# A change to a kernel

A Trainium2 kernel in raw Bass. Each change is traced through the code before it is run; then its result is given, and at the end why.

## The inputs

From the reference program:

~~~python
D_MODEL = 1024
BATCH = 1
SEQ = 512
DEPTH = 1
DEC_BATCH = 1
DEC_SEQ = 64
PAST_LEN = 512
CHUNK = 64
HEAD_DIM = 64
SWA_HEADS = 8
SWA_KV_HEADS = 2
SWA_GROUP = SWA_HEADS // SWA_KV_HEADS
WINDOW = 128
WINDOW_CHUNKS = WINDOW // CHUNK
SB_HEADS = 8
SB_BLOCK = 128
N_BUCKETS = 32
MAX_DISTANCE = 128
D_FF = 4 * D_MODEL
EPS = 1e-6
NEG_INF = -1e30
SWA_Q = SWA_HEADS * HEAD_DIM
SWA_KV = SWA_KV_HEADS * HEAD_DIM
SB_W = SB_HEADS * HEAD_DIM
D_IN = SWA_Q + 2 * SWA_KV + 3 * SB_W + 2 * D_MODEL
SPLITS = (SWA_Q, SWA_Q + SWA_KV, SWA_Q + 2 * SWA_KV, SWA_Q + 2 * SWA_KV + SB_W,
          SWA_Q + 2 * SWA_KV + 2 * SB_W, SWA_Q + 2 * SWA_KV + 3 * SB_W)
kernel_name = "streaming_swa_sink_stickbreak_hybrid_step"
_drawn_inputs = setup_inputs
def setup_inputs(seed: int = 0) -> dict:
    key = jax.random.key(seed)
    ks = jax.random.split(key, 20)
    f = jnp.float32
    def nrm(k, shape, scale):
        return jax.random.normal(k, shape, f) * scale
    swa_cache = min(WINDOW, PAST_LEN)
    return {
        "x_prompt": nrm(ks[0], (BATCH, SEQ, D_MODEL), 1.0),
        "x_sample": nrm(ks[1], (DEC_BATCH, DEC_SEQ, D_MODEL), 1.0),
        "cache_swa_k": nrm(ks[2], (DEPTH, DEC_BATCH, swa_cache, SWA_KV_HEADS, HEAD_DIM), 1.0),
        "cache_swa_v": nrm(ks[3], (DEPTH, DEC_BATCH, swa_cache, SWA_KV_HEADS, HEAD_DIM), 1.0),
        "cache_sb_k": nrm(ks[4], (DEPTH, DEC_BATCH, PAST_LEN, SB_HEADS, HEAD_DIM), 1.0),
        "cache_sb_v": nrm(ks[5], (DEPTH, DEC_BATCH, PAST_LEN, SB_HEADS, HEAD_DIM), 1.0),
        "rel_bias_table": nrm(ks[6], (N_BUCKETS, SWA_HEADS), 0.1),
        "g_norm1": 1.0 + nrm(ks[7], (DEPTH, D_MODEL), 0.05),
        "w_in": nrm(ks[8], (DEPTH, D_MODEL, D_IN), D_MODEL ** -0.5),
        "swa_sinks": nrm(ks[9], (DEPTH, SWA_HEADS), 0.5),
        "w_proj_a": nrm(ks[10], (DEPTH, SWA_Q, D_MODEL), SWA_Q ** -0.5),
        "w_proj_b": nrm(ks[11], (DEPTH, SB_W, D_MODEL), SB_W ** -0.5),
        "w_out": nrm(ks[12], (DEPTH, D_MODEL, D_MODEL), D_MODEL ** -0.5),
        "g_norm2": 1.0 + nrm(ks[13], (DEPTH, D_MODEL), 0.05),
        "w_up": nrm(ks[14], (DEPTH, D_MODEL, D_FF), D_MODEL ** -0.5),
        "w_down": nrm(ks[15], (DEPTH, D_FF, D_MODEL), D_FF ** -0.5),
        "g_final": 1.0 + nrm(ks[16], (D_MODEL,), 0.05),
    }
def setup_inputs(seed=0):
    import zlib
    import numpy as np
    out = dict(_drawn_inputs(seed))
    spreads = {}
    factors = {'cache_sb_k': 2.857, 'rel_bias_table': 8.0, 'swa_sinks': 8.0}
    for name, (base, spread) in spreads.items():
        noise = np.random.default_rng([zlib.crc32(name.encode()), seed]).standard_normal(out[name].shape)
        drawn = base * np.exp(spread * noise) if base else spread * noise
        out[name] = __import__('jax').numpy.asarray(drawn.astype(out[name].dtype))
    for name, factor in factors.items():
        out[name] = (out[name] * factor).astype(out[name].dtype)
    return out
~~~

## The kernel

This version passes the check below. Parts that the changes do not touch are left out, as marked.

~~~python
from contextlib import ExitStack
import numpy as np
import concourse.bass as bass
from concourse import mybir
F32 = mybir.dt.float32
F32R = mybir.dt.float32r
BF16 = mybir.dt.bfloat16
I32 = mybir.dt.int32
ALU = mybir.AluOpType
ACT = mybir.ActivationFunctionType
P = 128
D = 1024
KT = D // P
SEQ, NEW = 512, 64
TOK = SEQ + NEW
HALF = TOK // 2
TT = SEQ // P
PAST, WIN, CH = 512, 128, 64
HD, SBH, SWH, KVH = 64, 8, 8, 2
# ... lines 20 to 22 left out
NEG = -1e30
SIGN = -2 ** 31
QKV = 18
QA, KA, VA, QB, KB, VB = 0, 4, 5, 6, 10, 14
GATES = QKV * P
NB, RELS = 32, 384
# ... lines 29 to 31 left out
def width(t):
    return P if t < TT else NEW
def build(nc, x_prompt, x_sample, cache_swa_k, cache_swa_v, cache_sb_k, cache_sb_v, rel_table, g1, w_in, sinks,
          w_pa, w_pb, w_out, g2, w_up, w_down, gf, consts, onehot, y_prompt, y_sample, p_swa_k, p_swa_v,
          p_sb_k, p_sb_v, s_swa_k, s_swa_v, s_sb_k, s_sb_v):
    with ExitStack() as ctx:
        def sem(name):
            return ctx.enter_context(nc.semaphore(name))
        base = -(-nc.sbuf_base // 64) * 64
        def at(name, shape, dt, off):
            return nc.alloc_sbuf_tensor_at(name, shape, dt, offset=base + off)
# ... lines 43 to 48 left out
        w_hi = keep("w_hi", [P, 4, KT, P], F32R)
        w_lo = keep("w_lo", [P, 4, KT, P], F32R)
        raw = keep("raw", [P, 2, KT, 2 * P])
        a_hi = keep("a_hi", [P, KT, TOK], F32R)
        a_lo = keep("a_lo", [P, KT, TOK], F32R)
        xoff = top[0]
        xT = keep("xT", [P, KT, TOK])
        rms = keep("rms", [P, TOK])
        ident = keep("ident", [P, P])
# ... lines 58 to 64 left out
        nsink = keep("nsink", [P, SWH])
# ... lines 66 to 74 left out
        def work(name, shape, off, dt=F32):
            return at(name, shape, dt, wk + off)
        qkvT = work("qkvT", [P, QKV, TOK], 0)
        sp_hi = work("sp_hi", [P, SBW], 32256, F32R)
        sp_lo = work("sp_lo", [P, SBW], 37888, F32R)
        oa_hi = work("oa_hi", [P, 4, TOK], 43520, F32R)
        oa_lo = work("oa_lo", [P, 4, TOK], 43520 + 9216, F32R)
        gate = work("gate", [P, KT, TOK], 43520)
        m_a = work("m_a", [P, KT, TOK], 61952)
        ob_hi = work("ob_hi", [P, 4, TOK], 80384, F32R)
        ob_lo = work("ob_lo", [P, 4, TOK], 80384 + 9216, F32R)
        sp = work("sp", [P, SBW], 8192)
        cV = work("cV", [P, 4, 512], 0)
        k_st = work("k_st", [P, SEQ], 0)
        q_st = work("q_st", [P, SEQ], 2048)
# ... lines 90 to 97 stand in the diff
        s_sw = work("s_sw", [P, 2, 2, 2 * P], 70144)
# ... lines 99 to 105 stand in the diff
        oneh = work("oneh", [NB, RELS], 97024)
        table = work("table", [NB, SWH], 99072)
        x_rows = work("x_rows", [P, TT + 1, D], 61952)
        junk = work("junk", [P, D], 82432)
        rrep = work("rrep", [P, TT + 1, P], 86528)
        cst = work("cst", [P, 448], 89088)
        grow = work("grow", [2 * KT, P], 99200)
# ... lines 113 to 120 left out
        gf_b = work("gf_b", [P, D], 73472)
        rrep2 = work("rrep2", [P, TT + 1, P], 77568)
        pan = ctx.enter_context(nc.psum_tensor("pan", [P, 2, 2, 512], F32))
        att = ctx.enter_context(nc.psum_tensor("att", [P, 4, 512], F32))
        x_spill = nc.dram_tensor("x_spill", [P, KT, TOK], F32, kind="Internal").ap()
        toep = nc.dram_tensor("toep", [SWH, P, RELS], F32, kind="Internal").ap()
        raw_in = [sem("raw_in0"), sem("raw_in1")]
        w_hi_ready, w_lo_ready = sem("w_hi_ready"), sem("w_lo_ready")
        tile_out = sem("tile_out")
        tile_taken = sem("tile_taken")
        x_in = [sem(f"x_in{t}") for t in range(TT + 1)]
        const_in = sem("const_in")
        consts_ready = sem("consts_ready")
        gcol_out, gcol_ready = sem("gcol_out"), sem("gcol_ready")
        xT_out, xT_ready, h_hi_ready, h_ready = sem("xT_out"), sem("xT_ready"), sem("h_hi_ready"), sem("h_ready")
# ... lines 136 to 142 stand in the diff
        negm_ready, snk_ready, exp_ready, den_ready, rden_ready = sem("negm_ready"), sem("snk_ready"), sem("exp_ready"), sem("den_ready"), sem("rden_ready")
        p_ready, pT_out, pT_ready, swo_out, swo_hi, swo_taken = sem("p_ready"), sem("pT_out"), sem("pT_ready"), sem("swo_out"), sem("swo_hi"), sem("swo_taken")
        rows_out, vrows_ready, krows_ready = sem("rows_out"), sem("vrows_ready"), sem("krows_ready")
# ... lines 146 to 152 stand in the diff
        sq_ready, sq_added, h2_hi_ready, h2_ready = sem("sq_ready"), sem("sq_added"), sem("h2_hi_ready"), sem("h2_ready")
        uf_ready, u_hi_ready, u_ready = sem("uf_ready"), sem("u_hi_ready"), sem("u_ready")
        xo_out, xo_ready, gf_in, y_ready_v, y_ready_a = sem("xo_out"), sem("xo_ready"), sem("gf_in"), sem("y_ready_v"), sem("y_ready_a")
        zero_ready = sem("zero_ready")
        stored = sem("stored")
        def sw_cols(t):
            return slice(0, WIN + NEW) if t == TT else slice(P, 2 * P) if t == 0 else slice(0, 2 * P)
# ... lines 160 to 167 left out
        def first_panel(b):
            return b * 4 + 2
        def slot4(j):
            return (j + 2) % 4
# ... lines 172 to 174 left out
        PROMPT_KB = {0: (0, 0, 0, 512), 1: (2, 1024, 128, 384), 2: (1, 512, 256, 256), 3: (1, 768, 256, 256)}
        SAMPLE_KB = {0: (0, 0), 1: (0, 256), 2: (1, 512), 3: (1, 768), 4: (2, 1024)}
        PROMPT_ORDER, SAMPLE_ORDER = "BCA", "CBA"
        SW_ORDER = [TT, 0, 1, 2, 3]
        block = ctx.enter_context(nc.Block())
        @block.sync
        def _(sp_):
# ... lines 182 to 228 left out
            for rows, prompt, sample in ((kR, p_sb_k, s_sb_k), (vR, p_sb_v, s_sb_v)):
                sp_.dma_start(prompt.rearrange("(t p) n -> p t n", p=P), rows[:, 0:TT, :]).then_inc(stored, 16)
                sp_.dma_start(sample, rows[0:NEW, TT, :]).then_inc(stored, 16)
# ... lines 232 to 236 left out
            load(1, 21, wide(w_out, 0), 40)
            load(0, 22, wide(w_out, 1), 42)
            sp_.wait_ge(sbo_taken, 10)
# ... lines 240 to 245 stand in the diff
                                           [:, 4 * h:4 * h + 4, bass.ts(c * 4 + d, 256)]), c * 16 + 48 + 2 * d)
                for d in range(4):
# ... lines 248 to 255 stand in the diff
            sp_.wait_ge(y_ready_v, 3)
            sp_.dma_start(y_sample, x_out[0:NEW, TT, :]).then_inc(stored, 16)
# ... lines 258 to 269 stand in the diff
                                        w_hi[:, slot, :, :].bitcast(F32), ALU.subtract).then_inc(w_lo_ready, 1)
            split(0, 0, 0, 1)
            split(1, 0, 1, 2)
            with pool.Fori(0, 7) as b:
                for j in range(4):
                    split(slot4(j), 1 - j // 2, j % 2, first_panel(b) + j + 1)
# ... lines 276 to 281 left out
            with pool.Fori(9, BODIES) as b:
                for j in range(4):
                    split(slot4(j), 1 - j // 2, j % 2, first_panel(b) + j + 1)
        @block.scalar
        def _(act):
            def round_w(panel, j, loads):
                act.wait_ge(raw_in[1 - j // 2], loads * 32)
# ... lines 289 to 296 stand in the diff
                act.wait_ge(x_in[t], 16)
# ... lines 298 to 305 stand in the diff
            act.wait_ge(gcol_ready, 1)
            for k in range(KT):
                act.wait_ge(xT_ready, k + 1)
                nc.scalar.activation(a_hi[:, k, :], xT[:, k, :], ACT.Copy, scale=gcol[:, k:k + 1]).then_inc(h_hi_ready, 1)
            act.wait_ge(mean_ready, 1)
            nc.scalar.activation(rtok[:, 0:TT + 1], ss[:, 0:TT + 1], ACT.Sqrt).then_inc(root_ready, 1)
            act.preload_act_table_set("natural_log_exp_and_others")
# ... lines 313 to 322 stand in the diff
                        return i * 10 + (5 * q + n)
                    def exps(n):
                        w, r = width(SW_ORDER[n]), (5 * q + n) % 2
                        ks = sw_cols(SW_ORDER[n])
# ... lines 327 to 331 left out
                    def take_pT(n):
                        t, r = SW_ORDER[n], (5 * q + n) % 2
                        act.wait_ge(pT_out, g(n) + 1)
                        if t == TT:
                            for kb, kn in ((0, P), (1, NEW)):
                                last = nc.scalar.activation(pT[0:kn, r, 2 * kb:2 * kb + 2, 0:NEW],
                                                            att[0:kn, 2, kb * 256:kb * 256 + 256].rearrange("p (e n) -> p e n", e=2)[:, :, 0:NEW], ACT.Copy)
                        else:
# ... lines 340 to 378 stand in the diff
                    act.wait_ge(nabs_ready, u * 3 + n + 1)
                    nc.scalar.activation(sp[:, cs], sp[:, cs], ACT.Exp).then_inc(e_ready, 1)
                    if n:
                        ln(u, n - 1, order, wid)
                ln(u, 2, order, wid)
            def ln(u, n, order, wid):
                cs = slice(BANK[order[n]], BANK[order[n]] + wid[order[n]])
                act.wait_ge(e_ready, u * 3 + n + 1)
                nc.scalar.activation(sp[:, cs], sp[:, cs], ACT.Ln, bias=1.0).then_inc(l_ready, 1)
# ... lines 388 to 421 left out
            for n in range(KT):
                act.wait_ge(mf_ready, n + 1)
                nc.scalar.activation(a_hi[:, proj_tile(n), :], mg[:, n % 2, 1, :], ACT.Copy).then_inc(m_hi_ready, 1)
                if n % 2:
                    round_next(9, n // 2)
            for n in range(KT):
                act.wait_ge(tile_taken, 2 * (first_panel(10) + n) + 2)
                nc.scalar.activation(h_hi[:, n, :], xT[:, n, :], ACT.Copy, scale=gcol[:, KT + n:KT + n + 1]).then_inc(h2_hi_ready, 1)
                act.wait_ge(sq_added, n + 1)
                nc.scalar.activation(sq[:, n % 2, :], xT[:, n, :], ACT.Square).then_inc(sq_ready, 1)
                round_next(10 + n // 4, n % 4)
            def root(n):
                act.wait_ge(mean_ready, n)
# ... lines 435 to 445 stand in the diff
                with act.Fori(0, 2) as i:
                    for j in range(4):
# ... lines 448 to 453 stand in the diff
                act.wait_ge(tile_taken, 2 * (first_panel(26) + n) + 2)
                if n >= 2:
                    act.wait_ge(sq_added, 10 + n)
# ... lines 457 to 459 left out
            for t in (1, 3):
                nc.scalar.activation(x_out[:, t, :], x_out[:, t, :], ACT.Copy, scale=rtok[:, t:t + 1]).then_inc(y_ready_a, 1)
        @block.vector
        def _(dve):
            dve.wait_ge(const_in, 6 * 16)
# ... lines 465 to 491 left out
            def token_rms(n, spread=True):
# ... lines 493 to 495 left out
                if spread:
                    out = (rrep, rrep2)[n - 1]
                    nc.vector.tensor_copy(out[:], rtok[:, 0:TT + 1].unsqueeze(2).to_broadcast([P, TT + 1, P])).then_inc(rrep_ready, 1)
# ... lines 499 to 502 left out
            nc.vector.tensor_scalar(ss[:, 0:TT + 1], ss[:, 0:TT + 1], 1.0 / D, EPS, ALU.mult, ALU.add).then_inc(mean_ready, 1)
            token_rms(1)
            def take_qkv(panel, tile, buf):
                dve.wait_ge(tile_out, 2 * panel + 2)
                nc.vector.scalar_tensor_tensor(out=halves(qkvT[:, tile, :]), in0=pan_out(buf), scalar=qscale_of(tile),
# ... lines 508 to 539 stand in the diff
                    def scores(n):
                        t, r = SW_ORDER[n], (5 * q + n) % 2
                        w, ks = width(t), sw_cols(t)
                        dve.wait_ge(sc_out, g(n) + 1)
# ... lines 544 to 550 stand in the diff
                        ns = nsink[0:w, bass.ds(i * 4 + 2 * q, 2)]
                        nc.vector.scalar_tensor_tensor(out=negm[0:w, r, :], in0=mx[0:w, r, :], scalar=-1.0, in1=ns,
                                                       op0=ALU.mult, op1=ALU.min).then_inc(negm_ready, 1)
                        dve.wait_ge(negm_ready, g(n) + 1)
                        nc.vector.tensor_tensor(snk[0:w, r, :], negm[0:w, r, :], ns, ALU.subtract).then_inc(snk_ready, 1)
                    def norm(n):
                        t, r = SW_ORDER[n], (5 * q + n) % 2
                        w, ks = width(t), sw_cols(t)
                        dve.wait_ge(exp_ready, g(n) + 1)
                        nc.vector.tensor_tensor(den[0:w, r, :], den[0:w, r, :], snk[0:w, r, :], ALU.add).then_inc(den_ready, 1)
                        dve.wait_ge(den_ready, g(n) + 1)
                        nc.vector.reciprocal(rden[0:w, r, :], den[0:w, r, :]).then_inc(rden_ready, 1)
                        dve.wait_ge(rden_ready, g(n) + 1)
# ... lines 564 to 571 stand in the diff
                            last = nc.vector.tensor_tensor(oa_lo[e * HD:(e + 1) * HD, i * 2 + q, c0:c0 + w],
# ... lines 573 to 603 stand in the diff
                    cs = slice(BANK[bank], BANK[bank] + w)
                    dve.wait_ge(z_out, u * 3 + (n + 1))
                    nc.vector.tensor_scalar(sp[:, cs].bitcast(I32), att[:, BANK[bank] // 512, 0:w].bitcast(I32), SIGN, None,
                                            ALU.bitwise_or).then_inc(nabs_ready, 1)
                for n, bank in enumerate(order):
                    w = wid[bank]
                    cs = slice(BANK[bank], BANK[bank] + w)
                    dve.wait_ge(l_ready, u * 3 + (n + 1))
                    nc.vector.scalar_tensor_tensor(out=sp[:, cs], in0=att[:, BANK[bank] // 512, 0:w], scalar=0.0, in1=sp[:, cs],
                                                   op0=ALU.max, op1=ALU.add).then_inc(sp_ready, 1)
# ... lines 614 to 618 left out
            for u in range(2):
                sb_sums(u, SAMPLE_ORDER, SAMPLE_W)
                for n in range(4 * u, 4 * u + 4):
                    dve.wait_ge(tile_out, 2 * first_panel(4) + n + 1)
                    nc.vector.tensor_copy(halves(m_a[:, proj_tile(n), :]), pan_out(n % 2)).then_inc(tile_taken, 1)
# ... lines 624 to 639 stand in the diff
                        dve.wait_ge(sbo_hi, u + 1)
                        nc.vector.tensor_tensor(ob_lo[q * HD:(q + 1) * HD, i, 0:SEQ], att[0:HD, 3, :],
                                                ob_hi[q * HD:(q + 1) * HD, i, 0:SEQ].bitcast(F32), ALU.subtract).then_inc(sbo_taken, 1)
            def m_low(n):
                dve.wait_ge(m_hi_ready, n + 1)
                nc.vector.tensor_tensor(a_lo[:, proj_tile(n), :], mg[:, n % 2, 1, :], a_hi[:, proj_tile(n), :].bitcast(F32),
                                        ALU.subtract).then_inc(m_ready, 1)
            dve.wait_ge(ma_gated, KT)
            dve.wait_ge(gate_ready, 2 * KT)
            for n in range(KT):
                dve.wait_ge(tile_out, 2 * first_panel(9) + n + 1)
# ... lines 651 to 717 left out
        def _(pe):
            def mm3(out, wh, wl, xh, xl, first, last):
                for n, (w, x) in enumerate(((wh, xh), (wh, xl), (wl, xh))):
                    for h in range(2):
                        got = nc.tensor.matmul(out[:, h, 0:HALF], w, x[:, h * HALF:(h + 1) * HALF],
                                               start=first and n == 0, stop=last and n == 2)
                return got
            def panel(number, slot, buf, hi, lo, ks=range(KT), part=(0, KT), ready=None, taken=True):
                if part[0] == 0:
                    pe.wait_ge(w_lo_ready, number + 1)
                    if taken:
                        pe.wait_ge(tile_taken, 2 * number - 2)
                for n in range(*part):
                    k = ks[n]
                    if ready:
                        pe.wait_ge(ready[0], ready[1] + n + 1)
# ... lines 734 to 744 stand in the diff
            nc.tensor.matmul(att[0:SWH, 3, 0:RELS], table[:], oneh[:], start=True, stop=True).then_inc(frow_out, 1)
            pe.wait_ge(consts_ready, 1)
            nc.tensor.transpose(att[:, 2, 0:2 * KT], grow[:], ident[0:2 * KT, 0:2 * KT]).then_inc(gcol_out, 1)
            for k in range(KT):
                for t in range(TT + 1):
                    n = width(t)
                    if k == 0:
                        pe.wait_ge(x_in[t], 16)
                    if t == 0 and k == 1:
                        pe.wait_ge(frow_ready, 1)
# ... lines 755 to 757 left out
                    got = nc.tensor.transpose(att_wide(k % 2)[:, t * P:t * P + n], x_rows[0:n, t, k * P:(k + 1) * P], ident[0:n, 0:n])
                got.then_inc(xT_out, 1)
            panel(0, 0, 0, a_hi, a_lo, ready=(h_ready, 0), taken=False)
            def spread_rms(n, rep):
                pe.wait_ge(rrep_ready, n)
                for t in range(TT + 1):
                    w = width(t)
                    got = nc.tensor.matmul(att_wide(0)[:, t * P:t * P + w], rep[0:w, t, :], ident[0:w, 0:w], start=True, stop=True)
                got.then_inc(rms_out, 1)
            pe.wait_ge(xT_ready, KT)
# ... lines 768 to 775 stand in the diff
            for t in range(TT):
                nc.tensor.transpose(att[:, 0, t * P:(t + 1) * P], qkvT[:, VA, t * P:(t + 1) * P], ident[:])
            nc.tensor.transpose(att[0:NEW, 1, 0:P], qkvT[:, VA, SEQ:TOK], ident[:])
# ... lines 779 to 786 stand in the diff
                    def scores(n):
# ... lines 788 to 798 stand in the diff
                    def transpose_p(n):
                        t, r = SW_ORDER[n], (5 * q + n) % 2
                        w = width(t)
# ... lines 802 to 804 left out
                        for kb, _, kn in key_blocks(t):
                            for e in range(2):
                                c = (2 * kb + e) * P
                                got = nc.tensor.transpose(att[0:kn, 2, c:c + w], s_sw[0:w, r, e, kb * P:kb * P + kn], ident[0:w, 0:w])
                        got.then_inc(pT_out, 1)
                    def values(n):
                        t, r = SW_ORDER[n], (5 * q + n) % 2
                        w, blocks = width(t), key_blocks(t)
                        pe.wait_ge(pT_ready, g(n) + 1)
                        if g(n):
# ... lines 815 to 824 stand in the diff
                    transpose_p(0)
                    scores(2)
# ... lines 827 to 830 left out
                    part(1, (0, 4))
# ... lines 832 to 834 left out
                    transpose_p(3)
                    part(1, (4, KT))
# ... lines 837 to 862 stand in the diff
                rows = slice(u * HD, (u + 1) * HD)
                acc(att[:, 2, 0:4 * NEW], ident_b[:], smask[:], start=True)
                for h in range(4):
                    got = acc(att[0:NEW, 2, h * NEW:(h + 1) * NEW], qkvT[rows, KB + h, SEQ:TOK], qkvT[rows, QB + h, SEQ:TOK], stop=h == 3)
                got.then_inc(z_out, 1)
                for kbs in ((2, 3), (0, 1)):
                    for kb in kbs:
                        bank, c = SAMPLE_KB[kb]
                        for h in range(4):
                            got = acc(att[:, bank, c % 512 + h * NEW:c % 512 + (h + 1) * NEW], cKT[rows, h, kb * P:(kb + 1) * P],
                                      qkvT[rows, QB + h, SEQ:TOK], start=kb % 2 == 0 and h == 0, stop=kb % 2 == 1 and h == 3)
                    got.then_inc(z_out, 1)
            def tails(u, order, banks):
                for n, bank in enumerate(order):
                    pe.wait_ge(sp_split, u * 3 + (n + 1))
                    for out, terms in banks[bank]:
                        for m, (matrix, lo, c, w) in enumerate(terms):
                            for part in (sp_hi, sp_lo):
                                got = acc(out[:, lo:lo + w], matrix[:], part[:, c:c + w], stop=m == len(terms) - 1 and part is sp_lo)
                    got.then_inc(tail_out, 1)
            sample_tails = {bank: [] for bank in "ABC"}
            for kb in (4, 3, 2, 1, 0):
                bank, c = SAMPLE_KB[kb]
# ... lines 886 to 888 left out
            for kb in (3, 2, 1, 0):
                bank, c, q0, w = PROMPT_KB[kb]
                prompt_tails["ABC"[bank]].append((att[:, bank, c % 512:c % 512 + w],
                                                  [(suffix if k2 == kb else neg_ones, PROMPT_KB[k2][2] - q0, PROMPT_KB[k2][1], PROMPT_KB[k2][3])
                                                   for k2 in range(kb, 4)]))
            for u in range(2):
# ... lines 895 to 900 stand in the diff
                half_panel(18 + 2 * u, 0, slot4(2 * u), oa_hi, oa_lo)
                half_panel(18 + 2 * u, 1, slot4(2 * u), oa_hi, oa_lo)
                half_panel(19 + 2 * u, 0, slot4(2 * u + 1), oa_hi, oa_lo)
                tails(u, SAMPLE_ORDER, sample_tails)
                half_panel(19 + 2 * u, 1, slot4(2 * u + 1), oa_hi, oa_lo)
                pe.wait_ge(a_ready, 3 * u + 3)
                if u:
                    pe.wait_ge(sbo_taken, u)
                for h in range(4):
                    c = (2 * h + u) * HD
                    for kb in range(5):
                        v = vR[:, TT, c:c + HD] if kb == 4 else cV[:, kb, c:c + HD]
                        k0 = SAMPLE_KB[kb][1] + h * NEW
                        got = nc.tensor.matmul(att[0:HD, 3, h * NEW:(h + 1) * NEW], v, sp[:, k0:k0 + NEW], start=kb == 0, stop=kb == 4)
# ... lines 915 to 929 left out
            with pe.Fori(0, 4) as i:
                pe.wait_ge(sb_staged, i + 1)
                for q in range(2):
# ... lines 933 to 935 left out
                    number = first_panel(i + 5) + 2 * q
                    panel(number, slot4(2 * q), 0, a_hi, a_lo)
                    panel(number + 1, slot4(2 * q + 1), 1, a_hi, a_lo, part=(0, 4))
                    tails(u, PROMPT_ORDER, prompt_tails)
# ... lines 940 to 953 stand in the diff
                panel(first_panel(11) + j, slot4(j), j % 2, a_hi, a_lo)
            def feature_sums(n):
                for t in range(TT + 1):
                    w = width(t)
                    got = nc.tensor.matmul(att[0:w, 0, t:t + 1], sq_sum[:, t * P:t * P + w], ones1[:], start=True, stop=True)
                got.then_inc(ss_out, 1)
# ... lines 960 to 1026 left out
~~~

## The check

Each version is built for the chip and then run in the instruction-level simulator with its race detector on. The run must end, and the outputs must be finite and agree with the reference within bounds. A version can fail by a data race, a semaphore race, a deadlock, NaN or inf, wrong values, a read of memory that it has not written, or a refusal by the build. The simulator fills memory that was never written with NaN and refuses most reads of bytes that still belong to an earlier tile. The race detector takes semaphore waits and drains, with what follows from them, as order. Queue order serves between TensorE's matmuls and transposes, except in the row-tile case below; on another engine it does not order a compute instruction's write after an earlier compute instruction's read, whatever the distance. It also counts as data races, when nothing orders them, two engines on one PSUM bank and 32-partition quadrant, reads included; two matmuls from different row tiles of one tiling mode into one bank and quadrant; and two Pool instructions in which different Q7 cores both read or both write the same 16 partitions, the cores being counted from each operand's start partition. A wait on an engine's compute instruction covers its earlier compute instructions. Most reads of SBUF or PSUM bytes last written under another tensor's name are refused, padding included.

## Change 1, to the kernel above

~~~diff
--- before.py
+++ after.py
@@ -90,8 +90,7 @@
         v_st = work("v_st", [P, TT, P], 4096)
         vR = at("vR", [P, TT + 1, 512], F32, xoff)
         cKT = at("cKT", [P, 4, PAST], F32, xoff + 10240)
-        qa_st = at("qa_st", [HD, 4, TOK], F32, xoff + 4096)
-        b_st = at("b_st", [P, 4, 2 * P], F32, xoff)
+        qa_odd = at("qa_odd", [HD, 4, TOK], F32, xoff)
         kR = work("kR", [P, TT + 1, 512], 80384)
         ckR = work("ckR", [P, 4, 512], 90624)
         bias = work("bias", [P, SWH, 2 * P], 61952)
@@ -99,7 +98,6 @@
         pT = work("pT", [P, 2, 4, P], 74240)
         ka_st = work("ka_st", [HD, KVH, KEYS], 80384)
         vaR = work("vaR", [P, 6, P], 86016)
-        va_st = work("va_st", [P, 6, HD], 91904)
         kaR = work("kaR", [P, 2, P], 93440)
         ckaR = work("ckaR", [P, P], 94464)
         frow = work("frow", [SWH, RELS], 94976)
@@ -136,7 +134,7 @@
         ss_ready, ss_out, mean_ready, root_ready, rtok_ready = sem("ss_ready"), sem("ss_out"), sem("mean_ready"), sem("root_ready"), sem("rtok_ready")
         rrep_ready, rms_out, rms_ready = sem("rrep_ready"), sem("rms_out"), sem("rms_ready")
         spilled = sem("spilled")
-        frow_out, frow_ready, toep_out, bias_in, bias_ready = sem("frow_out"), sem("frow_ready"), sem("toep_out"), sem("bias_in"), sem("bias_ready")
+        frow_out, frow_ready, toep_out, bias_in = sem("frow_out"), sem("frow_ready"), sem("toep_out"), sem("bias_in")
         ca_in = sem("ca_in")
         va_out, va_rows = sem("va_out"), sem("va_rows")
         sw_staged, sc_out, max_ready = sem("sw_staged"), sem("sc_out"), sem("max_ready")
@@ -146,7 +144,7 @@
         csb_in, ckT_out, ckT_ready = sem("csb_in"), sem("ckT_out"), sem("ckT_ready")
         z_out, nabs_ready, e_ready, l_ready = sem("z_out"), sem("nabs_ready"), sem("e_ready"), sem("l_ready")
         sp_ready, sp_hi_ready, sp_split, tail_out, a_ready = sem("sp_ready"), sem("sp_hi_ready"), sem("sp_split"), sem("tail_out"), sem("a_ready")
-        sbo_out, sbo_hi, sbo_taken, sb_staged = sem("sbo_out"), sem("sbo_hi"), sem("sbo_taken"), sem("sb_staged")
+        sbo_out, sbo_hi, sbo_taken, sb_staged, v_staged = sem("sbo_out"), sem("sbo_hi"), sem("sbo_taken"), sem("sb_staged"), sem("v_staged")
         gate_ready, ma_gated = sem("gate_ready"), sem("ma_gated")
         mf_ready, m_hi_ready, m_ready = sem("mf_ready"), sem("m_hi_ready"), sem("m_ready")
         x_back = sem("x_back")
@@ -240,6 +238,8 @@
             sp_.dma_start(xT[:], x_spill).then_inc(x_back, 16)
             load(1, 23, wide(w_out, 2), 44)
             load(0, 24, wide(w_out, 3), 46)
+            sp_.wait_ge(m_ready, KT)
+            sp_.dma_start(gf_b[:], gf.unsqueeze(0).to_broadcast([P, D])).then_inc(gf_in, 16)
             with sp_.Fori(0, 4) as c:
                 for d in range(4):
                     load(1 - d % 2, None, (lambda h, c=c, d=d: w_up.rearrange("(k p) n -> p k n", p=P)
@@ -248,8 +248,6 @@
                     load(1 - d % 2, None, (lambda h, c=c, d=d: w_down.rearrange("(c k p) n -> c p k n", p=P, k=KT)
                                            [bass.ds(c, 1), :, 4 * h:4 * h + 4, d * 256:(d + 1) * 256]
                                            .rearrange("c p k n -> (c p) k n")), c * 16 + 56 + 2 * d)
-            sp_.wait_ge(m_ready, KT)
-            sp_.dma_start(gf_b[:], gf.unsqueeze(0).to_broadcast([P, D])).then_inc(gf_in, 16)
             for t in range(TT):
                 sp_.wait_ge((y_ready_v, y_ready_a)[t % 2], t // 2 + 1)
                 sp_.dma_start(y_prompt[t * P:(t + 1) * P, :], x_out[:, t, :]).then_inc(stored, 16)
@@ -258,12 +256,6 @@
             sp_.wait_ge(stored, (6 + 4 + TT + 1) * 16)
         @block.gpsimd
         def _(pool):
-            pool.dma_start(cst[:], consts).then_inc(const_in, 16)
-            pool.dma_start(grow[0:KT, :], g1.rearrange("(k p) -> k p", p=P)).then_inc(const_in, 16)
-            pool.dma_start(grow[KT:2 * KT, :], g2.rearrange("(k p) -> k p", p=P)).then_inc(const_in, 16)
-            pool.dma_start(oneh[:], onehot).then_inc(const_in, 16)
-            pool.dma_start(table[:], rel_table).then_inc(const_in, 16)
-            pool.dma_start(nsink[:], sinks.unsqueeze(0).to_broadcast([P, SWH])).then_inc(const_in, 16)
             def split(slot, rs, j, ready):
                 pool.wait_ge(w_hi_ready, ready)
                 nc.gpsimd.tensor_tensor(w_lo[:, slot, :, :], raw[:, rs, :, j * P:(j + 1) * P],
@@ -289,8 +281,20 @@
                 act.wait_ge(tile_out, 2 * panel - 6)
                 nc.scalar.activation(w_hi[:, slot4(j), :, :], raw[:, 1 - j // 2, :, (j % 2) * P:(j % 2 + 1) * P],
                                      ACT.Copy).then_inc(w_hi_ready, 1)
+            def round_at(n):
+                act.wait_ge(raw_in[n // 2 % 2], (n // 4 + 1) * 32)
+                act.wait_ge(tile_out, 2 * n - 6)
+                nc.scalar.activation(w_hi[:, n % 4, :, :], raw[:, n // 2 % 2, :, (n % 2) * P:(n % 2 + 1) * P], ACT.Copy).then_inc(w_hi_ready, 1)
             def round_next(b, j):
                 round_w(first_panel(b) + 4 + j, j, b + 2 + (j // 2))
+            act.dma_start(table[:], rel_table).then_inc(const_in, 16)
+            act.dma_start(oneh[:], onehot).then_inc(const_in, 16)
+            act.dma_start(cst[:], consts).then_inc(const_in, 16)
+            act.dma_start(grow[0:KT, :], g1.rearrange("(k p) -> k p", p=P)).then_inc(const_in, 16)
+            act.dma_start(grow[KT:2 * KT, :], g2.rearrange("(k p) -> k p", p=P)).then_inc(const_in, 16)
+            act.dma_start(nsink[:], sinks.unsqueeze(0).to_broadcast([P, SWH])).then_inc(const_in, 16)
+            act.wait_ge(frow_out, 1)
+            nc.scalar.activation(frow[:], att[0:SWH, 3, 0:RELS], ACT.Copy).then_inc(frow_ready, 1)
             act.wait_ge(zero_ready, 1)
             for t in range(TT + 1):
                 n = width(t)
@@ -298,8 +302,6 @@
                 if t:
                     act.wait_ge(ss_ready, t)
                 nc.scalar.activation(junk[0:n, :], x_rows[0:n, t, :], ACT.Square, accum_out=ss[0:n, t:t + 1]).then_inc(ss_ready, 1)
-            act.wait_ge(frow_out, 1)
-            nc.scalar.activation(frow[:], att[0:SWH, 3, 0:RELS], ACT.Copy).then_inc(frow_ready, 1)
             act.wait_ge(raw_in[0], 32)
             for j in range(2):
                 nc.scalar.activation(w_hi[:, j, :, :], raw[:, 0, :, j * P:(j + 1) * P], ACT.Copy).then_inc(w_hi_ready, 1)
@@ -313,10 +315,8 @@
             act.wait_ge(raw_in[1], 32)
             for j in range(2):
                 nc.scalar.activation(w_hi[:, 2 + j, :, :], raw[:, 1, :, j * P:(j + 1) * P], ACT.Copy).then_inc(w_hi_ready, 1)
-            for j in range(2, 4):
-                round_w(first_panel(0) + j, j, 2)
-            for j in range(4):
-                round_next(0, j)
+            for n in range(4, 11):
+                round_at(n)
             for i in range(2):
                 for q in range(2):
                     def g(n):
@@ -340,39 +340,29 @@
                             lo = 256 if t == 0 else 0
                             last = nc.scalar.activation(pT[:, r, lo // P:, :].rearrange("p a n -> p (a n)"), att[:, 2, lo:], ACT.Copy)
                         last.then_inc(pT_ready, 1)
-                    def o_hi(n):
-                        w, r, c0 = width(SW_ORDER[n]), (5 * q + n) % 2, SW_ORDER[n] * P
-                        act.wait_ge(swo_out, g(n) + 1)
-                        for e in range(2):
-                            last = nc.scalar.activation(oa_hi[e * HD:(e + 1) * HD, i * 2 + q, c0:c0 + w],
-                                                        att[0:HD, 3, e * P:e * P + w], ACT.Copy)
-                        last.then_inc(swo_hi, 1)
+                    m = 7 + 4 * i + 2 * q
                     exps(0)
                     exps(1)
-                    round_next(i + 1, 2 * q)
+                    round_at(m + 4)
                     take_pT(0)
+                    take_pT(1)
                     exps(2)
-                    o_hi(0)
-                    take_pT(1)
                     exps(3)
-                    o_hi(1)
                     take_pT(2)
+                    take_pT(3)
                     exps(4)
-                    o_hi(2)
-                    take_pT(3)
-                    round_next(i + 1, 2 * q + 1)
-                    o_hi(3)
+                    round_at(m + 5)
                     take_pT(4)
-                    o_hi(4)
+            for n in range(19, 21):
+                round_at(n)
             for j in range(4):
-                round_next(3, j)
+                act.wait_ge(ckT_out, j + 1)
+                nc.scalar.activation(cKT[:, j, :], att[:, 2 + j % 2, :], ACT.Copy).then_inc(ckT_ready, 1)
+            round_at(21)
             for t in range(TT + 1):
                 n = width(t)
-                act.wait_ge(rows_out, 2 * t + 1)
-                nc.scalar.activation(vR[0:n, t, :], att[0:n, (2 * t) % 4, :], ACT.Copy).then_inc(vrows_ready, 1)
-            for j in range(4):
-                act.wait_ge(ckT_out, j + 1)
-                nc.scalar.activation(cKT[:, j, :], att[:, (2 + j) % 4, :], ACT.Copy).then_inc(ckT_ready, 1)
+                act.wait_ge(rows_out, TT + 2 + t)
+                nc.scalar.activation(vR[0:n, t, :], att[0:n, t % 2, :], ACT.Copy).then_inc(vrows_ready, 1)
             def sb_logs(u, order, wid):
                 for n, bank in enumerate(order):
                     cs = slice(BANK[bank], BANK[bank] + wid[bank])
@@ -435,11 +425,12 @@
                 nc.scalar.activation(rtok[:, 0:TT + 1], ss[:, 0:TT + 1], ACT.Sqrt).then_inc(root_ready, 1)
             def up_body(c, i, norm=False):
                 for j in range(4):
+                    round_next(c * 4 + i + 12, j)
                     if norm and j == 0:
                         root(2)
                     act.wait_ge(uf_ready, c * 8 + i * 4 + (j + 1))
                     nc.scalar.activation(a_hi[:, i * 4 + j, :], up_f[:, j % 2, :], ACT.Copy).then_inc(u_hi_ready, 1)
-                    round_next(c * 4 + i + 12, j)
+            act.preload_act_table(ACT.Sqrt)
             up_body(0, 0, norm=True)
             up_body(0, 1)
             with act.Fori(0, 3) as c:
@@ -448,6 +439,7 @@
                         round_next(c * 4 + i + 14, j)
                 with act.Fori(0, 2) as i:
                     up_body(c + 1, i)
+            act.preload_act_table(ACT.Sqrt)
             for n in range(KT):
                 if n < 4:
                     round_next(26, n)
@@ -508,32 +500,32 @@
                                                in1=halves(rms[:]), op0=ALU.mult, op1=ALU.mult).then_inc(tile_taken, 2)
             def qscale_of(tile):
                 return qscale[:, bass.ds(tile, 1)] if not isinstance(tile, int) else qscale[:, tile:tile + 1]
-            for n in range(6):
+            for n in range(4):
                 take_qkv(n, n, n % 2)
+            dve.wait_ge(spilled, 16)
+            dve.wait_ge(tile_taken, 2 * KA)
+            nc.vector.tensor_copy(qa_odd[:], qkvT[HD:P, QA:QA + 4, :])
+            nc.vector.memset(vR[NEW:P, TT, :], 0.0)
+            take_qkv(KA, KA, 0)
+            dve.wait_ge(tile_taken, 2 * KA + 2)
+            for n in range(KVH):
+                src = qkvT[n * HD:(n + 1) * HD, KA, :]
+                nc.vector.tensor_copy(ka_st[:, n, 0:SEQ], src[:, 0:SEQ])
+                nc.vector.tensor_copy(ka_st[:, n, SEQ + WIN:], src[:, SEQ:TOK])
+            dve.wait_ge(bias_in, 16)
+            nc.vector.memset(bias[0:CH, :, WIN + CH:], NEG)
+            nc.vector.memset(bias[CH:P, :, 0:CH], NEG)
+            take_qkv(VA, VA, 1)
+            take_qkv(6, 6, 0)
             dve.wait_ge(va_out, 1)
-            nc.vector.tensor_copy(vaR[:, 0:TT, :].rearrange("p t n -> p (t n)"), att[:, 0, :]).then_inc(va_rows, 1)
+            for n in range(KVH):
+                last = nc.vector.tensor_copy(ka_st[:, n, SEQ:SEQ + WIN], att[n * HD:(n + 1) * HD, 1, 3 * P:4 * P])
+            last.then_inc(sw_staged, 1)
             nc.vector.tensor_copy(vaR[0:NEW, TT + 1, :], att[0:NEW, 1, 0:P]).then_inc(va_rows, 1)
             nc.vector.tensor_copy(kaR[:, 0, :], att[:, 1, P:2 * P]).then_inc(va_rows, 1)
             nc.vector.tensor_copy(kaR[0:NEW, 1, :], att[0:NEW, 1, 2 * P:3 * P]).then_inc(va_rows, 1)
-            for n in range(KVH):
-                src = qkvT[n * HD:(n + 1) * HD, KA, :]
-                nc.vector.tensor_copy(ka_st[:, n, 0:SEQ], src[:, 0:SEQ])
-                nc.vector.tensor_copy(ka_st[:, n, SEQ:SEQ + WIN], att[n * HD:(n + 1) * HD, 1, 3 * P:4 * P])
-                nc.vector.tensor_copy(ka_st[:, n, SEQ + WIN:], src[:, SEQ:TOK])
-            dve.wait_ge(bias_in, 16)
-            nc.vector.memset(bias[0:CH, :, WIN + CH:], NEG)
-            nc.vector.memset(bias[CH:P, :, 0:CH], NEG).then_inc(bias_ready, 1)
-            dve.wait_ge(bias_ready, 1)
-            dve.wait_ge(spilled, 16)
-            nc.vector.memset(vR[NEW:P, TT, :], 0.0)
+            nc.vector.tensor_copy(vaR[:, 0:TT, :].rearrange("p t n -> p (t n)"), att[:, 0, :]).then_inc(va_rows, 1)
             for i in range(2):
-                for e in range(2):
-                    nc.vector.tensor_copy(qa_st[:].rearrange("p (q e) t -> p q e t", e=2)[:, :, e, :],
-                                          qkvT[e * HD:(e + 1) * HD, 2 * i:2 * i + 2, :])
-                nc.vector.tensor_copy(va_st[:, 0:TT + 1, :], vaR[:, 0:TT + 1, i * HD:(i + 1) * HD])
-                nc.vector.tensor_copy(va_st[0:NEW, TT + 1, :], vaR[0:NEW, TT + 1, i * HD:(i + 1) * HD])
-                nc.vector.tensor_copy(b_st[:], bias[:, bass.ts(i, 4), :]).then_inc(sw_staged, 1)
-                dve.wait_ge(sw_staged, i + 1)
                 for q in range(2):
                     def g(n):
                         return i * 10 + (5 * q + n)
@@ -544,7 +536,7 @@
                         for e in range(2):
                             last = nc.vector.tensor_tensor_reduce(
                                 out=s_sw[0:w, r, e, ks], in0=att[0:w, r, e * 256 + ks.start:e * 256 + ks.stop],
-                                in1=b_st[0:w, 2 * q + e, ks], scale=1.0, scalar=NEG, op0=ALU.add, op1=ALU.max,
+                                in1=bias[0:w, 4 * i + 2 * q + e, ks], scale=1.0, scalar=NEG, op0=ALU.add, op1=ALU.max,
                                 accum_out=mx[0:w, r, e:e + 1])
                         last.then_inc(max_ready, 1)
                         dve.wait_ge(max_ready, g(n) + 1)
@@ -564,8 +556,12 @@
                         for e in range(2):
                             last = nc.vector.tensor_scalar(s_sw[0:w, r, e, ks], s_sw[0:w, r, e, ks], rden[0:w, r, e:e + 1], None, ALU.mult)
                         last.then_inc(p_ready, 1)
-                    def o_low(n):
-                        w, r, c0 = width(SW_ORDER[n]), (5 * q + n) % 2, SW_ORDER[n] * P
+                    def outputs(n):
+                        w, c0 = width(SW_ORDER[n]), SW_ORDER[n] * P
+                        dve.wait_ge(swo_out, g(n) + 1)
+                        for e in range(2):
+                            last = nc.vector.tensor_copy(oa_hi[e * HD:(e + 1) * HD, i * 2 + q, c0:c0 + w], att[0:HD, 3, e * P:e * P + w])
+                        last.then_inc(swo_hi, 1)
                         dve.wait_ge(swo_hi, g(n) + 1)
                         for e in range(2):
                             cols = oa_hi[e * HD:(e + 1) * HD, i * 2 + q, c0:c0 + w]
@@ -573,31 +569,33 @@
                                                            att[0:HD, 3, e * P:e * P + w], cols.bitcast(F32), ALU.subtract)
                         last.then_inc(swo_taken, 1)
                     def panel(j):
-                        take_qkv(first_panel(i + 1) + 2 * q + j, i * 4 + (6 + 2 * q + j), j)
+                        n = 7 + 4 * i + 2 * q + j
+                        take_qkv(n, n, n % 2)
                     scores(0)
                     scores(1)
                     norm(0)
                     norm(1)
                     panel(0)
                     scores(2)
-                    o_low(0)
+                    outputs(0)
                     scores(3)
                     norm(2)
-                    o_low(1)
+                    outputs(1)
                     norm(3)
                     scores(4)
-                    o_low(2)
+                    outputs(2)
                     norm(4)
                     panel(1)
-                    o_low(3)
-                    o_low(4)
-            for j in range(4):
-                take_qkv(14 + j, 14 + j, j % 2)
+                    outputs(3)
+                    outputs(4)
+            for n in range(15, QKV - 1):
+                take_qkv(n, n, n % 2)
             dve.wait_ge(stored, 6 * 16)
             for t in range(TT + 1):
                 n = width(t)
-                dve.wait_ge(rows_out, 2 * t + 2)
-                nc.vector.tensor_copy(kR[0:n, t, :], att[0:n, (2 * t + 1) % 4, :]).then_inc(krows_ready, 1)
+                dve.wait_ge(rows_out, t + 1)
+                nc.vector.tensor_copy(kR[0:n, t, :], att[0:n, t % 2, :]).then_inc(krows_ready, 1)
+            take_qkv(QKV - 1, QKV - 1, (QKV - 1) % 2)
             def sb_sums(u, order, wid):
                 for n, bank in enumerate(order):
                     w = wid[bank]
@@ -624,16 +622,20 @@
                 dve.wait_ge(sbo_hi, u + 1)
                 nc.vector.tensor_tensor(ob_lo[u * HD:(u + 1) * HD, :, SEQ:TOK], att[0:HD, 3, 0:4 * NEW].rearrange("p (h n) -> p h n", h=4),
                                         ob_hi[u * HD:(u + 1) * HD, :, SEQ:TOK].bitcast(F32), ALU.subtract).then_inc(sbo_taken, 1)
+            def stage(i):
+                nc.vector.tensor_copy(k_st[:], qkvT[:, i + KB, 0:SEQ])
+                nc.vector.tensor_copy(q_st[:], qkvT[:, i + QB, 0:SEQ]).then_inc(sb_staged, 1)
+            stage(0)
             for part in range(2):
                 with dve.Fori(2 * part, 2 * part + 2) as i:
-                    nc.vector.tensor_copy(k_st[:], qkvT[:, i + KB, 0:SEQ])
-                    nc.vector.tensor_copy(q_st[:], qkvT[:, i + QB, 0:SEQ])
-                    nc.vector.tensor_copy(v_st[:], vR[:, 0:TT, bass.ts(i, P)]).then_inc(sb_staged, 1)
+                    nc.vector.tensor_copy(v_st[:], vR[:, 0:TT, bass.ts(i, P)]).then_inc(v_staged, 1)
                     if part:
                         dve.wait_ge(ma_gated, i * 4 - 4)
                     for q in range(2):
                         u = i * 2 + (2 + q)
                         sb_sums(u, PROMPT_ORDER, PROMPT_W)
+                        if q:
+                            stage((i + 1) % 4)
                         for j in range(2 * q, 2 * q + 2):
                             dve.wait_ge(tile_out, 2 * (first_panel(i + 5) + j) + 2)
                             nc.vector.tensor_tensor(halves(gate[:, (i - 2 * part) * 4 + j, :]), pan_out(j % 2), halves(rms[:]), ALU.mult).then_inc(tile_taken, 2)
@@ -734,11 +736,13 @@
                     got = mm3(pan[:, buf, :, :], w_hi[:, slot, k, :], w_lo[:, slot, k, :], hi[:, k, :], lo[:, k, :], n == 0, n == KT - 1)
                 if part[1] == KT:
                     got.then_inc(tile_out, 2)
-            def half_panel(number, c2, slot, hi, lo):
+            def half_panel(number, c2, slot, hi, lo, last=None):
                 if c2 == 0:
                     pe.wait_ge(w_lo_ready, number + 1)
                 pe.wait_ge(tile_taken, 2 * number - 1 + c2)
                 for k in range(4):
+                    if last and k == 3:
+                        pe.wait_ge(*last)
                     got = mm3(pan[:, c2, :, :], w_hi[:, slot, 4 * c2 + k, :], w_lo[:, slot, 4 * c2 + k, :], hi[:, k, :], lo[:, k, :], k == 0, k == 3)
                 got.then_inc(tile_out, 1)
             pe.wait_ge(const_in, 6 * 16)
@@ -768,8 +772,8 @@
             pe.wait_ge(h_hi_ready, KT)
             spread_rms(1, rrep)
             panel(1, 1, 1, a_hi, a_lo, taken=False)
-            for j in range(4):
-                panel(2 + j, slot4(j), j % 2, a_hi, a_lo)
+            for n in range(2, 7):
+                panel(n, n % 4, n % 2, a_hi, a_lo)
             pe.wait_ge(tile_taken, 12)
             pe.wait_ge(rms_ready, 1)
             pe.wait_ge(ca_in, 32)
@@ -779,8 +783,9 @@
             nc.tensor.transpose(att[:, 1, P:2 * P], qkvT[:, KA, SEQ - P:SEQ], ident[:])
             nc.tensor.transpose(att[0:NEW, 1, 2 * P:3 * P], qkvT[:, KA, SEQ:TOK], ident[:])
             nc.tensor.transpose(att[:, 1, 3 * P:4 * P], ckaR[:], ident[:]).then_inc(va_out, 1)
+            pe.wait_ge(va_rows, 3)
+            pe.wait_ge(sw_staged, 1)
             for i in range(2):
-                pe.wait_ge(sw_staged, i + 1)
                 for q in range(2):
                     def g(n):
                         return i * 10 + (5 * q + n)
@@ -788,11 +793,13 @@
                         t, r = SW_ORDER[n], (5 * q + n) % 2
                         w, ks = width(t), sw_cols(t)
                         k0 = SEQ if t == TT else 0 if t == 0 else (t - 1) * P
+                        if g(n) == 0:
+                            pe.wait_ge(va_rows, 4)
                         if n >= 2:
                             pe.wait_ge(max_ready, g(n) - 1)
                         for e in range(2):
                             got = nc.tensor.matmul(att[0:w, r, e * 256 + ks.start:e * 256 + ks.stop],
-                                                   qa_st[:, 2 * q + e, t * P:t * P + w], ka_st[:, i, k0:k0 + ks.stop - ks.start], start=True, stop=True)
+                                                   (qkvT[0:HD], qa_odd)[e][:, 2 * i + q, t * P:t * P + w], ka_st[:, i, k0:k0 + ks.stop - ks.start], start=True, stop=True)
                         got.then_inc(sc_out, 1)
                     def key_blocks(t):
                         return [(0, TT, P), (1, TT + 1, NEW)] if t == TT else [(1, 0, P)] if t == 0 else [(0, t - 1, P), (1, t, P)]
@@ -815,10 +822,11 @@
                             pe.wait_ge(swo_taken, g(n))
                         for m, (kb, vt, kn) in enumerate(blocks):
                             got = nc.tensor.matmul(att[0:HD, 3, 0:256].rearrange("p (e n) -> p e n", e=2)[:, :, 0:w],
-                                                   va_st[0:kn, vt, :], pT[0:kn, r, 2 * kb:2 * kb + 2, 0:w], start=m == 0, stop=m == len(blocks) - 1)
+                                                   vaR[0:kn, vt, i * HD:(i + 1) * HD], pT[0:kn, r, 2 * kb:2 * kb + 2, 0:w], start=m == 0, stop=m == len(blocks) - 1)
                         got.then_inc(swo_out, 1)
                     def part(j, ks):
-                        panel(first_panel(i + 1) + 2 * q + j, slot4(2 * q + j), j, a_hi, a_lo, part=ks)
+                        n = 7 + 4 * i + 2 * q + j
+                        panel(n, n % 4, n % 2, a_hi, a_lo, part=ks)
                     scores(0)
                     scores(1)
                     part(0, (0, KT))
@@ -837,26 +845,33 @@
                     values(3)
                     transpose_p(4)
                     values(4)
-            for j in range(4):
-                panel(14 + j, slot4(j), j % 2, a_hi, a_lo)
-            pe.wait_ge(tile_taken, 36)
+            for n in range(15, QKV - 1):
+                panel(n, n % 4, n % 2, a_hi, a_lo)
+            def rows(first, t, bank):
+                n = width(t)
+                for f in range(4):
+                    got = nc.tensor.transpose(att[0:n, bank, f * P:(f + 1) * P], qkvT[:, first + f, t * P:t * P + n], ident[:])
+                got.then_inc(rows_out, 1)
+            pe.wait_ge(tile_taken, 2 * VB)
             pe.wait_ge(swo_taken, 20)
             for t in range(TT + 1):
-                n = width(t)
+                if t >= 2:
+                    pe.wait_ge(krows_ready, t - 1)
+                rows(KB, t, t % 2)
+            pe.wait_ge(csb_in, 32)
+            for j in range(4):
+                if j >= 2:
+                    pe.wait_ge(ckT_ready, j - 1)
+                for k in range(4):
+                    got = nc.tensor.transpose(att[:, 2 + j % 2, k * P:(k + 1) * P], ckR[:, k, j * P:(j + 1) * P], ident[:])
+                got.then_inc(ckT_out, 1)
+            panel(QKV - 1, (QKV - 1) % 4, (QKV - 1) % 2, a_hi, a_lo)
+            pe.wait_ge(tile_taken, 2 * QKV)
+            pe.wait_ge(krows_ready, TT + 1)
+            for t in range(TT + 1):
                 if t >= 2:
                     pe.wait_ge(vrows_ready, t - 1)
-                    pe.wait_ge(krows_ready, t - 1)
-                for m, first in enumerate((VB, KB)):
-                    for f in range(4):
-                        got = nc.tensor.transpose(att[0:n, (2 * t + m) % 4, f * P:(f + 1) * P], qkvT[:, first + f, t * P:t * P + n], ident[:])
-                    got.then_inc(rows_out, 1)
-            pe.wait_ge(csb_in, 32)
-            pe.wait_ge(vrows_ready, TT + 1)
-            pe.wait_ge(krows_ready, TT + 1)
-            for j in range(4):
-                for k in range(4):
-                    got = nc.tensor.transpose(att[:, (2 + j) % 4, k * P:(k + 1) * P], ckR[:, k, j * P:(j + 1) * P], ident[:])
-                got.then_inc(ckT_out, 1)
+                rows(VB, t, t % 2)
             def acc(out, lhsT, rhs, start=False, stop=False):
                 return nc.tensor.matmul(out, lhsT, rhs, start=start, stop=stop, skip_group_check=True)
             def sample_scores(u):
@@ -895,6 +910,7 @@
                 if u == 0:
                     pe.wait_ge(ckT_ready, 4)
                     pe.wait_ge(consts_ready, 2)
+                    pe.wait_ge(vrows_ready, TT + 1)
                 else:
                     pe.wait_ge(a_ready, 3)
                 sample_scores(u)
@@ -940,14 +956,15 @@
                     panel(number + 1, slot4(2 * q + 1), 1, a_hi, a_lo, part=(4, KT))
                     pe.wait_ge(a_ready, u * 3 + 3)
                     pe.wait_ge(sbo_taken, u)
+                    pe.wait_ge(v_staged, i + 1)
                     for kb in range(TT):
                         c, q0 = PROMPT_KB[kb][1] + (P if kb == 3 else 0), kb * P
                         got = acc(att[0:HD, 3, q0:SEQ], v_st[:, kb, q * HD:(q + 1) * HD], sp[:, c:c + SEQ - q0], start=kb == 0, stop=kb == TT - 1)
                     got.then_inc(sbo_out, 1)
-            pe.wait_ge(sbo_taken, 10)
+            pe.wait_ge(sbo_taken, 8)
             for n in range(KT):
-                half_panel(first_panel(9) + n // 2, n % 2, slot4(n // 2), ob_hi, ob_lo)
-            pe.wait_ge(tile_taken, 2 * first_panel(10))
+                half_panel(first_panel(9) + n // 2, n % 2, slot4(n // 2), ob_hi, ob_lo, last=(sbo_taken, 10) if n == 0 else None)
+            pe.wait_ge(tile_taken, 2 * first_panel(10) - 1)
             for j in range(4):
                 panel(first_panel(10) + j, slot4(j), j % 2, a_hi, a_lo, ks=[proj_tile(n) for n in range(KT)], ready=(m_ready, 0) if j == 0 else None)
             for j in range(4):
~~~

### Trace

1. The hunks, in order.
   - `qa_odd` [64,4,576] at xoff replaces `qa_st` and `b_st`; `va_st` and `bias_ready` go; `v_staged` is added.
   - Sync: the `gf_b` load moves ahead of the up/down weight loads.
   - The six constant DMAs move from Pool to ACT; the `frow` copy moves earlier.
   - ACT: `round_at(n)` replaces the early `round_w`/`round_next` calls. `o_hi` leaves, the order of `take_pT` and `exps` changes, and cKT comes before vR. `round_next` moves up in `up_body`; two table preloads are added.
   - DVE: takes are reordered, with `qa_odd` and `ka_st` built early. `bias` and `vaR` are used directly, `outputs` does both oa halves, and kR precedes take 17. `stage()` runs ahead.
   - PE: panels 0..6, then 7..14 in the loop, then 15, 16, then K rows, ckT, panel 17 and V rows. `half_panel(last=...)`, `v_staged`, `sbo_taken` 8 and `2 * first_panel(10) - 1` are new.

2. `qa_odd` takes 4·576·4 = 9216 bytes at xoff on partitions 0..63. The memset of `vR[NEW:P, TT, :]` covers bytes 8192..10239 on partitions 64..127, so the two are disjoint. Is xT still in use? `spilled` 16 covers the spill, and `tile_taken` 2·KA = 8 follows takes 0..3, which consume panels built from a_hi and a_lo. PE sees `qa_odd` through `sw_staged` 1. ACT writes vR over it only after `rows_out` 6, later on PE than every score.

3. Head mapping: old index 2q+e within group i is head 4i+2q+e, so tile 2i+q and half e. `(qkvT[0:HD], qa_odd)[e][:, 2 * i + q, ...]` gives that, and `bias[0:w, 4 * i + 2 * q + e, ks]` agrees. Both operands start at partition 0: one row tile.

4. `bias_ready` is removed. What orders the NEG memsets before the DVE reads? `take_qkv(VA, VA, 1)` follows them and raises `tile_taken` to 12. PE waits for 12 before `va_out`, and DVE waits `va_out` 1 before any score. That chain orders the memsets. `ka_st` reads tile KA after `tile_taken` 10, the sixth unit beyond take 3's 8 being unneeded: take 4 gives 10 exactly.

5. Staging and PSUM: PE waits `va_rows` 3 and `sw_staged` 1, and `scores(0)` adds `va_rows` 4. The fourth increment is the bank 0 copy, so bank 0 is not overwritten while DVE reads it; bank 1 was finished by count 3. Sync's waits on `va_rows` and `sw_staged`, if any, are in left-out lines 182 to 228.

6. `round_at`: n=4 has raw 0, load count 2, slot 0; n=11 has raw 1, count 3, slot 3; n=18 has raw 1, count 5, slot 2. The old formula for panel 18 (`round_next(3, 0)`) also gave raw 1, count 5, slot 2. The ranges 0..3, 4..10, 11..18, 19..20 and 21 make 22 panels, as before. Each `tile_out` wait 2n-6 is the finish of panel n-4: n=10 needs 14 (panels 0..6), n=18 needs 36-6 = 30 (panels 0..14), where part(1) of the last group is panel 14. PE finishes it without `take_pT(4)`. Raw load 18 is now needed inside the loop; its place on Sync is left out.

7. Attention cycle: ACT takes pT 0 and 1 before `exps(2)`. `transpose_p(1)` needs `norm(1)`, which needs only `exps(1)`. `transpose_p(3)` needs `norm(3)` and so `exps(3)`, which precedes `take_pT(3)`; `norm(4)` follows `exps(4)`. DVE's `outputs(0)` needs `values(0)` and so only `take_pT(0)`. No cycle appears.

8. `o_hi` had also made ACT wait for `swo_out`. Does `take_pT(n)` still follow the PE read by `values(n-2)`? It waits `pT_out` of transpose n. `transpose_p(4)` visibly follows `values(3)`; the placing of the transposes for n=2 is in left-out lines 827 to 834. The printed lines show no reversed pair. Bank 3 now has DVE alone as reader, with PE behind `swo_taken`; the two oa writes are separated by `swo_hi`.

9. Rows: `tile_taken` 2·VB = 28 covers tiles 0..13 for K. DVE waits `rows_out` t+1; PE waits `krows_ready` t-1 before reusing bank t%2. ckT uses banks 2 and 3 with `ckT_ready` j-1. Panel 17 needs 32, and DVE has reached 34. V rows give `rows_out` 6..10, equal to `TT + 2 + t`, after `krows_ready` 5. ACT's `round_at(21)` needs `tile_out` 36, panel 17, which precedes V rows and needs only ckT from ACT. `sample_scores(0)` waits `vrows_ready` 5 and `ckT_ready` 4, so banks 0..2 are free.

10. cV spans work bytes 0..8191, over query tiles 0..3, which PE now reads through the whole loop. Which wait guards the cV load is left out. ckR overlapped the old `va_st`, so its load already had to follow the last `values`; nothing printed shows cV earlier.

11. `stage`: `stage(0)` follows `sbo_hi` 2, when PE has finished with cV. Inside iteration i at q=1 it follows `sb_sums(u)`, whose third `z_out` wait covers every score read of k_st and q_st. Counts reach i+2, and PE waits i+1. For i=3 the modulo reads tiles 10 and 6, which lie outside sp (8192..13823) and sp_hi (from 32256). v_st is rewritten after the previous group's `sbo_hi`, and PE waits `v_staged`. PE scores for the next group come after its own wait on `a_ready` u*3+3.

12. Tail: `sbo_taken` is 8 after i=2, so ob tiles 0..2 are complete; k=3 waits 10. Panel 42 uses buffer 0, released when the n=6 half is taken: 76+7 = 83 = `2 * first_panel(10) - 1`. Panel 43 itself waits 84.

13. `up_body`: `round_next` at j needs panel 50+j done, which depends on earlier takes, not on this copy. With `root(2)` behind it at j=0, PE must finish panel 50 without `rms`; that order is left out, though the first norm runs panel 0 before `spread_rms`. `gf_b` (73472..77567) waits `m_ready` 8, after m_a's last read. `m_ready` needs panels up to 41, loaded already, so Sync does not block itself.

14. Constants: six DMAs on ACT total 96; PE and DVE wait for all 96. The Trainium skill's DMA page says that the full count means the data has landed. `frow` needs only `frow_out`, which follows the constants.

15. No printed line leads to a failure. The riskiest new access is PE's direct read of query tiles and `vaR` through the loop, closed by `sw_staged` 1 and `va_rows` 4 on the producer side, with Sync's unseen waits as the residue. The forecast is a pass.

Verdict before the run: it passes the check (chance of passing: 73 in 100).

### Result

The version passed the check.

## Why change 1 passed

A near version failed with a data race:

~~~text
RaceCondition: Single-core race (core 0)
READ(qkvT_73) without proper synchronization with prior op WRITE(qkvT_73) which is DVE instruction #41, but this READ is only synchronized with DVE instructions through #40.
Prior Instruction I-1526 : DVE TensorScalarPtr out=[dt.float32@qkvT_73_set+1152:[[10368, 128], [1, 576]]] in=[dt.float32@pan_set:[[2048, 128], [512, 2], [1, 288]], dt.float32@qscale_63_set+2:[[18, 128], [1, 1]], dt.float32@rms_55_set:[[576, 128], [1, 576]]] op0=AluOpType.mult reverse0=False op1=AluOpType.mult reverse1=False apply_transpose=False is_tensor_scalar_addr=False is_scalar_tensor_tensor=True is_tensor_tensor_scan=False negate_second_output=False  update:S[tile_taken]+=2
[cut]
~~~

From that version to this one:

~~~diff
--- before.py
+++ after.py
@@ -504,7 +504,9 @@
                 take_qkv(n, n, n % 2)
             dve.wait_ge(spilled, 16)
+            dve.wait_ge(tile_taken, 2 * KA)
             nc.vector.tensor_copy(qa_odd[:], qkvT[HD:P, QA:QA + 4, :])
             nc.vector.memset(vR[NEW:P, TT, :], 0.0)
             take_qkv(KA, KA, 0)
+            dve.wait_ge(tile_taken, 2 * KA + 2)
             for n in range(KVH):
                 src = qkvT[n * HD:(n + 1) * HD, KA, :]
~~~

The place most easily broken is DVE reading back its own `take_qkv` writes. `qa_odd` copies `qkvT[HD:P, QA:QA + 4, :]` straight after takes 0..3.

Without a wait, the only order comes through PE. Take 3 waits for panel 3, and panel 3 waits `tile_taken` 2·3−2 = 4, so only takes 0 and 1 are covered. `dve.wait_ge(tile_taken, 2 * KA)` asks for 8, all four takes.

The near version lacked this wait. Its message names the write at `qkvT` +1152 = 2·576 with `qscale` +2, which is take 2, DVE #41; the read is synchronized only through #40, matching the PE chain. The message does not print the reader; in the printed code only the `qa_odd` copy reads tile 2 while the chain still stops at take 1, since PE's reads wait for `tile_taken` 12.

The second added line, `dve.wait_ge(tile_taken, 2 * KA + 2)`, asks for 10 and does the same for take 4 before the `ka_st` copies of tile KA. Panel 4 itself waits only 6. No run shows that line missing alone.

The check takes semaphore waits and drains as order, and the message shows that DVE's queue did not order this read after the write. The Trainium skill's VectorE page likewise says that the DRAIN does not make a same-engine read-after-write safe. Later readers go through `tile_taken` 12, `sw_staged` and `va_rows`.

On a chip. No chip run of this version is shown, and a pass in the simulator leaves that open.

The trace in hindsight. The forecast was right, but the main risk was only half closed. Step 2 quotes the wait for 8 yet ties it to "panels built from a_hi and a_lo", not to DVE's own read of tiles 0..3.

Step 4 is false in "the sixth unit beyond take 3's 8 being unneeded": 10 − 8 is 2 units, exactly take 4's increment, and they order the `ka_st` copies after it.

The recounts in steps 6, 9, 11 and 12 hold: 22 rounded panels, 32 and 34, tiles 10 and 6, 83. Steps 5, 6, 8, 10 and 13 rest partly on left-out lines; the pass settles those doubts for the simulator only.

To carry over. When a DVE copy is moved up close behind the DVE writes of its source, count which of those writes a semaphore wait covers. A chain through PE may stop some writes short, here at take 1 of takes 0..3.
